# Modulated state-space block, output projection, two layer norms, squared-ReLU MLP

A Trainium2 kernel in Tile, and a series of changes to it. Each change is traced through the code, then its result is given.

The kernel modulates the input with AdaLN terms, runs a chunked state-space layer over 8 head groups and 8 chunks of 128 tokens, projects back to 1024 columns, and ends with a layer norm, a squared-ReLU MLP and a second layer norm. Large matmuls split each fp32 operand into a high and a low F32R part and sum three products in PSUM; `nc.scalar` or `nc.vector` makes the high part, and `nc.gpsimd` or `nc.vector` the low part. The gated state-space result goes through `y_dram` to `out_pass`, which gates the projection with `g1b` and adds it to `res`; `up` and `down` then add the MLP to `res`. Pools on both sides of SBUF are opened and closed by phase, and data dependencies and slot releases are ordered by semaphores that the scheduler places from the traced accesses. `issue_after` only adds an issue order on one engine.

## The inputs

The reference program's inputs, by name, type and shape:

~~~text
x: float32 [1, 1024, 1024]
c: float32 [1, 1024]
ada_w: float32 [1, 1024, 6144]
ada_b: float32 [1, 6144]
ln1_g: float32 [1, 1024]
ln1_b: float32 [1, 1024]
ln2_g: float32 [1, 1024]
ln2_b: float32 [1, 1024]
mlp_w1: float32 [1, 1024, 4096]
mlp_w2: float32 [1, 4096, 1024]
ssm_w_in: float32 [1, 1024, 6176]
ssm_conv_w: float32 [1, 4, 4096]
ssm_conv_b: float32 [1, 4096]
ssm_dt_bias: float32 [1, 32]
ssm_a_log: float32 [1, 32]
ssm_d: float32 [1, 32]
ssm_norm_w: float32 [1, 2048]
ssm_w_out: float32 [1, 2048, 1024]
attn_w_qkv: float32 [0, 1024, 3072]
attn_lq1: float32 [0, 64]
attn_lk1: float32 [0, 64]
attn_lq2: float32 [0, 64]
attn_lk2: float32 [0, 64]
attn_subln_w: float32 [0, 128]
attn_w_out: float32 [0, 1024, 1024]
~~~

## The kernel

This version passes the check below.

~~~python
import math
from contextlib import ExitStack
import concourse.bass as bass
import concourse.tile as tile
from concourse import mybir
from concourse.masks import make_identity
from concourse._compat import with_exitstack
F32 = mybir.dt.float32
F32R = mybir.dt.float32r
AF = mybir.ActivationFunctionType
ALU = mybir.AluOpType
PSUM = bass.MemoryType.PSUM
DRAM = bass.MemoryType.DRAM
P = 128
D = 1024
S = 1024
KT = D // P
NG = 8
HPG = 4
NH = 32
HD = 64
DI = 2048
FF = 4096
NF = FF // P
C = 128
NC = S // C
ALPHA = 2.0 ** 0.25
EPS = 1e-5
@with_exitstack
def trunk(ctx: ExitStack, tc: tile.TileContext, a: dict, out: bass.AP):
    nc = tc.nc
    vec, act, pool, pe, sp = nc.vector, nc.scalar, nc.gpsimd, nc.tensor, nc.sync
    dram = ctx.enter_context(tc.tile_pool(name="dram", bufs=1, space=DRAM))
    y_dram = [dram.tile([P, S], F32, name=f"y_dram{k}", tag=f"y_dram{k}") for k in range(DI // P)]
    a_dram = dram.tile([NC * NH, C], F32, name="a_dram")
    con = ctx.enter_context(tc.tile_pool(name="con", bufs=1))
    def const(shape, name, dt=F32):
        return con.tile(shape, dt, name=name, tag=name)
    phA = ExitStack()
    ca = phA.enter_context(tc.tile_pool(name="ca", bufs=1, reuse_waits="tile"))
    def consta(shape, name, dt=F32):
        return ca.tile(shape, dt, name=name, tag=name)
    c_sb = consta([P, KT], "c_sb")
    act.dma_start(c_sb, a["c"])
    adab = consta([P, 6, KT], "adab")
    act.dma_start(adab, a["ada_b_cols"])
    ident = const([P, P], "ident")
    make_identity(nc, ident)
    ones = consta([P, P], "ones")
    vec.memset(ones, 1.0)
    ones_r = consta([P, P], "ones_r", F32R)
    vec.tensor_copy(ones_r, ones)
    triu = consta([P, P], "triu")
    pool.affine_select(triu, ones, pattern=[[1, P]], compare_op=ALU.is_ge, fill=0.0, base=0, channel_multiplier=-1)
    trils = consta([P, P], "trils")
    pool.affine_select(trils, ones, pattern=[[-1, P]], compare_op=ALU.is_ge, fill=0.0, base=-1, channel_multiplier=1)
    ii = consta([P, 2, NH], "ii")
    vec.memset(ii, 0.0)
    for i in range(4):
        rows = slice(i * NH, (i + 1) * NH)
        vec.tensor_copy(ii[rows, i // 2, :], ident[rows, rows])
    eps_c = const([P, 1], "eps_c")
    vec.memset(eps_c, EPS)
    csil = consta([P, KT], "csil")
    act.activation(csil, c_sb, AF.Silu)
    mod2 = const([P, 2, KT], "mod2")
    g1b = const([P, D], "g1b")
    g2b = const([P, D], "g2b")
    ln1c = const([P, 2, KT], "ln1c")
    h2s = const([P, KT], "h2s")
    h2b = const([P, KT], "h2b")
    psm = ctx.enter_context(tc.tile_pool(name="psm", bufs=2, space=PSUM))
    mod1 = consta([P, KT, 2], "mod1")
    convw = consta([P, 32, 4], "convw")
    convb = consta([P, 32], "convb")
    dcol = consta([P, DI // P], "dcol")
    nwcol = consta([P, DI // P], "nwcol")
    dtb = consta([P, NH], "dtb")
    nega = consta([P, NH], "nega")
    dt = consta([P, NC, NH], "dt")
    acs = consta([P, NC, NH], "acs")
    wend = consta([P, NC, NH], "wend")
    dcb = consta([P, NC, NH], "dcb")
    hp = phA.enter_context(tc.tile_pool(name="hp", bufs=1, reuse_waits="tile"))
    hh = hp.tile([P, KT, S], F32R, name="hh", tag="hh")
    hl = hp.tile([P, KT, S], F32R, name="hl", tag="hl")
    wp = phA.enter_context(tc.tile_pool(name="wp", bufs=2, reuse_waits="tile"))
    queue = {}
    def load_behind(dst, src, what="head"):
        with tc.issue_after(queue[what]):
            sp.dma_start(dst, src)
    def high(src, hi, eng):
        return (act.copy if eng is act else eng.tensor_copy)(hi, src)
    def low(src, hi, lo, eng):
        eng.tensor_tensor(lo, src, hi.bitcast(F32), op=ALU.subtract)
    def split(src, hi, lo, e_hi, e_lo):
        high(src, hi, e_hi)
        low(src, hi, lo, e_lo)
    def passes(xh, xl, wh, wl):
        return ((wh, xh), (wl, xh), (wh, xl))
    def load_w(t):
        raw = wp.tile([P, KT, P], F32, name="wraw", tag="wraw", bufs=4)
        load_behind(raw, a["w_in"][t])
        hi = wp.tile([P, KT, P], F32R, name="whi", tag="whi")
        lo = wp.tile([P, KT, P], F32R, name="wlo", tag="wlo")
        split(raw, hi, lo, act, pool)
        return hi, lo
    def proj(t):
        hi, lo = load_w(t)
        ps = psm.tile([P, 2, 512], F32, name="mm", tag="mm")
        for hf in range(2):
            ts = slice(hf * 512, hf * 512 + 512)
            for k in range(KT):
                for i, (w_, x_) in enumerate(((hi, hh), (lo, hh), (hi, hl))):
                    pe.matmul(ps[:, hf, :], lhsT=w_[:, k, :], rhs=x_[:, k, ts],
                              start=(k == 0 and i == 0), stop=(k == KT - 1 and i == 2))
        return ps
    def conv(ps, ct, dst, tmp=None):
        src = ps.rearrange("p a b -> p (a b)")
        if tmp is None:
            act.activation(dst, src, AF.Identity, scale=convw[:, ct, 3:4], bias=convb[:, ct:ct + 1])
        else:
            act.copy(tmp, src)
            src = tmp
            vec.tensor_scalar(dst, src, convw[:, ct, 3:4], convb[:, ct:ct + 1], op0=ALU.mult, op1=ALU.add)
        for j in range(1, 4):
            vec.scalar_tensor_tensor(dst[:, j:S], src[:, 0:S - j], convw[:, ct, 3 - j:4 - j], dst[:, j:S],
                                     op0=ALU.mult, op1=ALU.add)
        act.activation(dst, dst, AF.Silu)
    sbA = ExitStack()
    gp = sbA.enter_context(tc.tile_pool(name="gp", bufs=2, side="right", reuse_waits="tile"))
    hd = ExitStack()
    psh = hd.enter_context(tc.tile_pool(name="psh", bufs=1, space=PSUM))
    hdp = hd.enter_context(tc.tile_pool(name="hdp", bufs=2, reuse_waits="tile"))
    hring = gp.tile([P, 2, S], F32, name="hring", tag="zt", bufs=1)
    hps = [psm.tile([P, 2, 512], F32, name="mm", tag="mm") for _ in range(2)]
    hps.append(psh.tile([P, 2, 512], F32, name="mmh", tag="mmh"))
    pd = psh.tile([4 * NH, 512], F32, name="pd", tag="pd")
    def head_mod(j):
        ada = hdp.tile([P, KT, 2 * P], F32, name="ada", tag="ada", bufs=3)
        for q in range(4 if j == 0 else 1):
            n = 2 if j == 0 else KT
            sp.dma_start(ada[:, q * n:(q + 1) * n, :], a["ada_a"][j][:, q * n:(q + 1) * n, :])
        xt = hdp.tile([P, S], F32, name="xt", tag="xt", bufs=3)
        sp.dma_start(xt, a["xT"][j])
        wr = hdp.tile([P, 3 * P], F32, name="wr", tag="wr")
        queue["head"] = sp.dma_start(wr, a["w_head"][j]).ins
        if j == 2:
            sp.dma_start(convw, a["conv_w"])
            sp.dma_start(convb, a["conv_b"])
        if j == 0:
            wdr = gp.tile([P, KT, NH], F32, name="wdr", tag="Bt")
            sp.dma_start(wdr, a["w_dt"])
            wd = hdp.tile([P, KT, 6 * NH], F32R, name="wd", tag="wd", bufs=1)
            zeros = consta([P, 2 * NH], "zeros")
            vec.memset(zeros, 0.0)
            for q in (0, 4):
                vec.tensor_copy(wd[:, :, q * NH:(q + 2) * NH], zeros.unsqueeze(1).broadcast_to([P, KT, 2 * NH]))
            split(wdr, wd[:, :, 2 * NH:3 * NH], wd[:, :, 3 * NH:4 * NH], vec, vec)
            queue["wd"] = wd
        wh = hdp.tile([P, 3 * P], F32R, name="wh", tag="wh")
        wl = hdp.tile([P, 3 * P], F32R, name="wl", tag="wl")
        split(wr, wh, wl, act, pool)
        acc = hdp.tile([P, 2, 2 * P], F32, name="macc", tag="macc")
        for k in range(KT):
            av_ = acc[:, k % 2, :]
            if k < 2:
                vec.tensor_scalar(av_, ada[:, k, :], csil[:, k:k + 1], None, op0=ALU.mult)
            else:
                vec.scalar_tensor_tensor(av_, ada[:, k, :], csil[:, k:k + 1], av_, op0=ALU.mult, op1=ALU.add)
        pm = psh.tile([P, 2], F32, name="pm", tag="pm")
        for i in range(2):
            for q in range(2):
                mm_ = pe.matmul(pm[:, i:i + 1], lhsT=acc[:, q, i * P:(i + 1) * P], rhs=ones[:, 0:1],
                                start=(q == 0), stop=(q == 1))
        queue["pm"] = mm_.ins
        vec.tensor_scalar(mod1[:, j, 0:1], pm[:, 0:1], adab[:, 1, j:j + 1], 1.0, op0=ALU.add, op1=ALU.add)
        vec.tensor_scalar(mod1[:, j, 1:2], pm[:, 1:2], adab[:, 0, j:j + 1], None, op0=ALU.add)
        hf32 = hring[:, j % 2, :]
        act.activation(hh[:, j, :], xt, AF.Identity, scale=mod1[:, j, 0:1], bias=mod1[:, j, 1:2])
        act.activation(hf32, xt, AF.Identity, scale=mod1[:, j, 0:1], bias=mod1[:, j, 1:2])
        (vec if j % 2 == 0 or j == KT - 1 else pool).tensor_tensor(hl[:, j, :], hf32, hh[:, j, :].bitcast(F32), op=ALU.subtract)
        return wh, wl
    def head_mm(j, w, lo):
        wh, wl = w
        wd = queue["wd"]
        for n in range(3):
            for hf in range(2):
                ts = slice(hf * 512, hf * 512 + 512)
                for w_, x_ in (((wh, hl), ) if lo else ((wh, hh), (wl, hh))):
                    pe.matmul(hps[n][:, hf, :], lhsT=w_[:, n * P:(n + 1) * P], rhs=x_[:, j, ts],
                              start=(j == 0 and w_ is wh and not lo), stop=(j == KT - 1 and lo))
        for hf in range(2):
            pe.matmul(pd, lhsT=wd[:, j, (2 - 2 * hf) * NH:(6 - 2 * hf) * NH],
                      rhs=(hl if lo else hh)[:, j, hf * 512:hf * 512 + 512],
                      start=(j == 0 and not lo and hf == 0), stop=(j == KT - 1 and lo and hf == 1))
    w = head_mod(0)
    for j in range(KT):
        head_mm(j, w, False)
        nxt = head_mod(j + 1) if j + 1 < KT else None
        with tc.issue_after(queue["pm"]):
            head_mm(j, w, True)
        w = nxt
    for dst, name in ((dcol, "d"), ):
        load_behind(dst[0:64, :], a["ssm_d"][0:1, :].partition_broadcast(64).squeeze(1))
        load_behind(dst[64:128, :], a["ssm_d"][1:2, :].partition_broadcast(64).squeeze(1))
    load_behind(nwcol, a["norm_w"])
    sp.dma_start(dtb, a["dt_bias"].partition_broadcast(P).squeeze(1))
    sp.dma_start(nega, a["a_log"].partition_broadcast(P).squeeze(1))
    load_behind(ln1c, a["ln1_cols"])
    def new_group():
        return dict(
            B=gp.tile([P, S], F32, name="Bt", tag="Bt"),
            C=gp.tile([P, S], F32, name="Ct", tag="Ct"),
            x=gp.tile([P, 2, S], F32, name="xs", tag="xs"),
            y=[None, None],
        )
    groups = [new_group()]
    for ps, ct, dst in zip(hps, (16, 24, 0), (groups[0]["B"], groups[0]["C"], groups[0]["x"][:, 0, :])):
        conv(ps, ct, dst, hdp.tile([P, S], F32, name="ctmp", tag="ada", bufs=3))
    dtv = hdp.tile([4 * NH, 512], F32, name="dtv", tag="xt", bufs=3)
    act.copy(dtv, pd)
    pdt = psh.tile([P, NC, NH], F32, name="pdt", tag="pm")
    for c in range(NC):
        pe.matmul(pdt[:, c, :], lhsT=dtv[:, (c % 4) * C:(c % 4 + 1) * C], rhs=ii[:, c // 4, :], start=True, stop=True)
    scr = hdp.tile([P, 8, NC, NH], F32, name="scr", tag="ada", bufs=3)
    names = []
    def small(name):
        names.append(name)
        return scr[:, len(names) - 1]
    v = small("v")
    vec.tensor_tensor(v, pdt, dtb.unsqueeze(1).broadcast_to([P, NC, NH]), op=ALU.add)
    e = small("e")
    vec.scalar_tensor_tensor(e, v, -1.0, v, op0=ALU.mult, op1=ALU.max)
    act.activation(e, e, AF.Exp, scale=-1.0)
    den = small("den")
    vec.tensor_scalar(den, e, 2.0, None, op0=ALU.add)
    vec.reciprocal(den, den)
    vec.tensor_tensor(e, e, den, op=ALU.mult)
    s2 = small("s2")
    vec.tensor_tensor(s2, e, e, op=ALU.mult)
    pl = small("pl")
    vec.tensor_scalar(pl, s2, 1.0 / 15.0, None, op0=ALU.mult)
    for q in (13, 11, 9, 7, 5, 3):
        vec.scalar_tensor_tensor(pl, pl, 1.0 / q, s2, op0=ALU.add, op1=ALU.mult)
    vec.scalar_tensor_tensor(pl, pl, 1.0, e, op0=ALU.add, op1=ALU.mult)
    vec.tensor_scalar(v, v, 0.0, None, op0=ALU.max)
    vec.scalar_tensor_tensor(dt, pl, 2.0, v, op0=ALU.mult, op1=ALU.add)
    act.activation(nega, nega, AF.Exp)
    av = small("av")
    vec.scalar_tensor_tensor(av, dt, -1.0, nega.unsqueeze(1).broadcast_to([P, NC, NH]), op0=ALU.mult, op1=ALU.mult)
    avf = av.rearrange("p a b -> p (a b)")
    for lhs, dst, fn in ((triu, acs, AF.Copy), (trils, wend, AF.Exp), (ones, dcb, AF.Exp)):
        pa = psh.tile([P, NC * NH], F32, name="pa", tag="pm")
        pe.matmul(pa, lhsT=lhs, rhs=avf, start=True, stop=True)
        if fn == AF.Copy:
            vec.tensor_copy(dst.rearrange("p a b -> p (a b)"), pa)
        else:
            act.activation(dst.rearrange("p a b -> p (a b)"), pa, fn)
    acsf = acs.rearrange("p a b -> p (a b)")
    pat = psh.tile([P, 2, P], F32, name="pat", tag="pm")
    for i in range(2):
        pe.transpose(pat[:, i, :], acsf[:, i * P:(i + 1) * P], identity=ident)
    at = scr[:, 7].rearrange("p a b -> p (a b)").rearrange("p (i l) -> p i l", i=2)
    vec.tensor_copy(at, pat)
    sp.dma_start(a_dram.rearrange("(i p) l -> p i l", p=P), at)
    hd.close()
    ssp = sbA.enter_context(tc.tile_pool(name="ssp", bufs=2, reuse_waits="tile"))
    pss = sbA.enter_context(tc.tile_pool(name="pss", bufs=1, space=PSUM, reuse_waits="tile"))
    def ssd_chunk(g, c):
        G = groups[g]
        ts = slice(c * C, (c + 1) * C)
        hs = slice(g * HPG, (g + 1) * HPG)
        last = c == NC - 1
        if c % 4 == 0:
            G["y"][c // 4] = ssp.tile([P, 2, 512], F32, name="y", tag="y", bufs=3)
        yt = G["y"][c // 4]
        ar = ssp.tile([P, HPG, C], F32, name="ar", tag="ar")
        r0 = c * NH + g * HPG
        sp.dma_start(ar, a_dram[r0:r0 + HPG, :].partition_broadcast(P))
        px = pss.tile([P, 512], F32, name="px", tag="px")
        pe.transpose(px[:, 0:P], G["x"][:, 0, ts], identity=ident)
        pe.transpose(px[:, P:2 * P], G["x"][:, 1, ts], identity=ident)
        if not last:
            pe.transpose(px[:, 2 * P:3 * P], G["B"][:, ts], identity=ident)
        pe.matmul(px[:, 3 * P:4 * P], lhsT=G["B"][:, ts], rhs=G["C"][:, ts], start=True, stop=True)
        X = ssp.tile([P, HPG, HD], F32, name="X", tag="X")
        vec.tensor_tensor(X, px[:, 0:2 * P].rearrange("p (h d) -> p h d", h=HPG),
                          dt[:, c, hs].unsqueeze(2).broadcast_to([P, HPG, HD]), op=ALU.mult)
        cbm = ssp.tile([P, C], F32, name="cbm", tag="cbm")
        vec.tensor_tensor(cbm, px[:, 3 * P:4 * P], triu, op=ALU.mult)
        if not last:
            bt = ssp.tile([P, P], F32, name="bt", tag="bt")
            act.copy(bt, px[:, 2 * P:3 * P])
            xd = ssp.tile([P, HPG, HD], F32, name="xd", tag="xd")
            vec.tensor_tensor(xd, X, wend[:, c, hs].unsqueeze(2).broadcast_to([P, HPG, HD]), op=ALU.mult)
        dec = ssp.tile([P, HPG, C], F32, name="dec", tag="dec")
        for h in range(HPG):
            vec.tensor_scalar(dec[:, h, :], ar[:, h, :], acs[:, c, g * HPG + h:g * HPG + h + 1], 0.0,
                              op0=ALU.subtract, op1=ALU.min)
        act.activation(dec, dec, AF.Exp)
        vec.tensor_tensor(dec, dec, cbm.unsqueeze(1).broadcast_to([P, HPG, C]), op=ALU.mult)
        if c > 0:
            ea = ssp.tile([P, HPG, C], F32, name="ea", tag="ea")
            act.activation(ea, ar, AF.Exp)
            pool.tensor_tensor(ea, ea, G["C"][:, ts].unsqueeze(1).broadcast_to([P, HPG, C]), op=ALU.mult)
        py = pss.tile([P, 2, C], F32, name="py", tag="py")
        H = G.get("H")
        for j in range(2):
            for i in range(2):
                h = 2 * j + i
                pe.matmul(py[i * HD:(i + 1) * HD, j, :], lhsT=X[:, h, :], rhs=dec[:, h, :],
                          start=True, stop=(c == 0))
            if c > 0:
                for i in range(2):
                    h = 2 * j + i
                    pe.matmul(py[i * HD:(i + 1) * HD, j, :], lhsT=H[:, h, :], rhs=ea[:, h, :],
                              start=False, stop=True)
        for j in range(2):
            o = (c % 4) * C
            vec.scalar_tensor_tensor(yt[:, j, o:o + C], G["x"][:, j, ts], dcol[:, 2 * g + j:2 * g + j + 1],
                                     py[:, j, :], op0=ALU.mult, op1=ALU.add)
        if not last:
            pst = pss.tile([P, HPG, HD], F32, name="pst", tag="pst")
            pe.matmul(pst.rearrange("p h d -> p (h d)"), lhsT=bt, rhs=xd.rearrange("p h d -> p (h d)"),
                      start=True, stop=True)
            hn = ssp.tile([P, HPG, HD], F32, name="hn", tag="hn")
            if c == 0:
                vec.tensor_copy(hn, pst)
            else:
                vec.tensor_tensor(hn, H, dcb[:, c, hs].unsqueeze(2).broadcast_to([P, HPG, HD]), op=ALU.mult)
                vec.tensor_tensor(hn, hn, pst, op=ALU.add)
            G["H"] = hn
    def gate(g, T):
        G = groups[g]
        yt = G["y"][T]
        ts = slice(T * 512, T * 512 + 512)
        gt = yt
        pool.tensor_tensor(gt, yt, G["z"][:, :, ts], op=ALU.mult)
        s0 = ssp.tile([P, 512], F32, name="s0", tag="s0")
        s1 = ssp.tile([P, 512], F32, name="s1", tag="s1")
        act.activation(s0, gt[:, 0, :], AF.Square)
        sq = act.activation(s1, gt[:, 1, :], AF.Square)
        with tc.issue_after(sq.ins):
            act.preload_act_table_set("natural_log_exp_and_others")
        vec.tensor_tensor(s0, s0, s1, op=ALU.add)
        sh = ssp.tile([P, 512], F32R, name="sh", tag="sh")
        sl = ssp.tile([P, 512], F32R, name="sl", tag="sl")
        split(s0, sh, sl, vec, vec)
        pr = pss.tile([P, 512], F32, name="pr", tag="pr")
        pe.matmul(pr, lhsT=ones_r, rhs=sh, start=True, stop=False)
        pe.matmul(pr, lhsT=ones_r, rhs=sl, start=False, stop=True)
        m = ssp.tile([P, 512], F32, name="m", tag="s1")
        vec.tensor_scalar(m, pr, 1.0 / 256.0, EPS, op0=ALU.mult, op1=ALU.add)
        r = ssp.tile([P, 512], F32, name="r", tag="sl")
        act.activation(r, m, AF.Ln)
        act.activation(r, r, AF.Exp, scale=-0.5)
        q = ssp.tile([P, 512], F32, name="q", tag="s0")
        act.activation(q, r, AF.Square)
        vec.tensor_tensor(q, m, q, op=ALU.mult)
        vec.scalar_tensor_tensor(r, q, 3.0, r, op0=ALU.subtract, op1=ALU.mult)
        for j in range(2):
            vec.scalar_tensor_tensor(gt[:, j, :], gt[:, j, :], nwcol[:, 2 * g + j:2 * g + j + 1], r,
                                     op0=ALU.mult, op1=ALU.mult)
            sp.dma_start(y_dram[2 * g + j][:, ts], gt[:, j, :])
    def mods_block(b):
        acc = ssp.tile([P, 512], F32, name="mac", tag="mac", bufs=1)
        for kq in range(4):
            ad = ssp.tile([P, 2, 512], F32, name="adr", tag="adr", bufs=1)
            sp.dma_start(ad, a["ada_r"][b, kq])
            for i in range(2):
                k = kq * 2 + i
                if k == 0:
                    vec.tensor_scalar(acc, ad[:, 0, :], csil[:, 0:1], None, op0=ALU.mult)
                else:
                    vec.scalar_tensor_tensor(acc, ad[:, i, :], csil[:, k:k + 1], acc, op0=ALU.mult, op1=ALU.add)
        pm = pss.tile([P, 512], F32, name="pmr", tag="pr")
        if b < 4:
            for i in range(4):
                pe.matmul(pm[:, i:i + 1], lhsT=acc[:, i * P:(i + 1) * P], rhs=ones[:, 0:1], start=True, stop=True)
            w, o = b // 2, (b % 2) * 4
            vec.tensor_tensor(mod2[:, w, o:o + 4], pm[:, 0:4], adab[:, 3 + w, o:o + 4], op=ALU.add)
        else:
            pe.matmul(pm, lhsT=ones, rhs=acc, start=True, stop=True)
            dst = (g1b if b < 6 else g2b)[:, (b % 2) * 512:(b % 2) * 512 + 512]
            vec.tensor_tensor(dst, pm, dst, op=ALU.add)
    load_behind(g1b, a["ada_b_rows"][0:1, :].partition_broadcast(P).squeeze(1))
    load_behind(g2b, a["ada_b_rows"][1:2, :].partition_broadcast(P).squeeze(1))
    vec.tensor_scalar(nwcol, nwcol, -0.5, None, op0=ALU.mult)
    def emit_z(g, j):
        if j == 0:
            groups[g]["z"] = gp.tile([P, 2, S], F32, name="zt", tag="zt", bufs=1)
        ps = proj(2 * g + j)
        act.activation(groups[g]["z"][:, j, :], ps.rearrange("p a b -> p (a b)"), AF.Silu)
    work = []
    def pop(n):
        for _ in range(min(n, len(work))):
            work.pop(0)()
    debt = 0.0
    slots = []
    for g in range(NG):
        slots += [("B", g, 0), ("C", g, 0), ("x", g, 0), ("x", g, 1)]
        if g > 0:
            slots += [("z", g - 1, 0), ("z", g - 1, 1)]
    slots += [("z", NG - 1, 0), ("z", NG - 1, 1)]
    slots = slots[3:]
    for n, (kind, g, j) in enumerate(slots):
        if kind == "B":
            groups.append(new_group())
        if kind == "z":
            emit_z(g, j)
            if j == 1:
                work += [lambda g=g: gate(g, 0), lambda g=g: gate(g, 1)]
        else:
            base = {"B": 32 + g, "C": 40 + g, "x": 16 + 2 * g + j}[kind]
            ps = proj(base)
            conv(ps, base - 16, groups[g]["x"][:, j, :] if kind == "x" else groups[g][kind])
            if kind == "x" and j == 1:
                work += [lambda g=g, c=c: ssd_chunk(g, c) for c in range(NC)]
        if n % 5 == 0 and n // 5 < 8:
            mods_block(n // 5)
        debt += 2.0 if g == NG - 1 else 10.0 / 6.0
        pop(int(debt))
        debt -= int(debt)
    pop(len(work))
    sbA_close = sbA.close
    sbA_close()
    phA.close()
    ps2 = ctx.enter_context(tc.tile_pool(name="ps2", bufs=2, space=PSUM, reuse_waits="tile"))
    per = ctx.enter_context(tc.tile_pool(name="per", bufs=1, side="right", reuse_waits="tile"))
    h2h = per.tile([P, KT, S], F32R, name="h2h", tag="h2h")
    h2l = per.tile([P, KT, S], F32R, name="h2l", tag="h2l")
    res = per.tile([P, NC, D], F32, name="res", tag="res")
    def rstd_of(pl_, var, n, nm):
        m = pl_.tile([P, n], F32, name="rm" + nm, tag="rm" + nm)
        vec.tensor_scalar(m, var, EPS, None, op0=ALU.add)
        r = pl_.tile([P, n], F32, name="rr" + nm, tag="rr" + nm)
        act.activation(r, m, AF.Ln)
        act.activation(r, r, AF.Exp, scale=-0.5)
        q = pl_.tile([P, n], F32, name="rq" + nm, tag="rq" + nm)
        vec.tensor_tensor(q, r, r, op=ALU.mult)
        vec.tensor_tensor(q, q, m, op=ALU.mult)
        vec.tensor_scalar(q, q, -0.5, 1.5, op0=ALU.mult, op1=ALU.add)
        vec.tensor_tensor(r, r, q, op=ALU.mult)
        return r
    def stats(pl_, src, mv, nm):
        st = pl_.tile([P, 2, 6], F32, name="st" + nm, tag="st" + nm)
        for i in range(2):
            vec.bn_stats(st[:, i, :], src[:, i * 512:(i + 1) * 512])
        vec.bn_aggr(mv, st.rearrange("p a b -> p (a b)"))
    lnp = ctx.enter_context(tc.tile_pool(name="lnp", bufs=1, reuse_waits="tile"))
    lg = lnp.tile([P, D], F32, name="lg", tag="lg")
    lbb = lnp.tile([P, D], F32, name="lbb", tag="lbb")
    ob = ExitStack()
    ob_pool = ob.enter_context(tc.tile_pool(name="ob", bufs=2, side="right", reuse_waits="tile"))
    yp0 = ExitStack()
    yp0_pool = yp0.enter_context(tc.tile_pool(name="yp0", bufs=1, reuse_waits="tile"))
    vec.scalar_tensor_tensor(h2s, mod2[:, 1, :], 1.0, ln1c[:, 0, :], op0=ALU.add, op1=ALU.mult)
    vec.scalar_tensor_tensor(h2b, mod2[:, 1, :], 1.0, ln1c[:, 1, :], op0=ALU.add, op1=ALU.mult)
    vec.tensor_tensor(h2b, h2b, mod2[:, 0, :], op=ALU.add)
    def ln1(T, sts):
        mv = lnp.tile([P, 4, 2], F32, name="mv", tag="mv")
        for t in range(4):
            vec.bn_aggr(mv[:, t, :], sts[t].rearrange("p a b -> p (a b)"))
        r = rstd_of(lnp, mv[:, :, 1], 4, "1")
        for t in range(4):
            row = res[:, T * 4 + t, :]
            vec.tensor_scalar(row, row, mv[:, t, 0:1], r[:, t:t + 1], op0=ALU.subtract, op1=ALU.mult)
        ts = slice(T * 512, T * 512 + 512)
        for k in range(KT):
            if k % 2 == 0:
                pt = ps2.tile([P, 2, 512], F32, name="mm2", tag="mm2")
            for t in range(4):
                pe.transpose(pt[:, k % 2, t * P:(t + 1) * P], res[:, T * 4 + t, k * P:(k + 1) * P], identity=ident)
            h2 = lnp.tile([P, 512], F32, name="h2", tag="h2", bufs=2)
            act.activation(h2, pt[:, k % 2, :], AF.Identity, scale=h2s[:, k:k + 1], bias=h2b[:, k:k + 1])
            queue["h2"] = high(h2, h2h[:, k, ts], vec).ins
            low(h2, h2h[:, k, ts], h2l[:, k, ts], vec if k % 2 == 0 else pool)
    def residual(T):
        for t in range(4):
            row = res[:, T * 4 + t, :]
            vec.tensor_tensor(row, row, lg, op=ALU.mult)
            vec.tensor_tensor(row, row, lbb, op=ALU.add)
    KL = 2
    def y_tiles(T, k, yp):
        if T == 1 and k < KT:
            return h2h[:, k, 512:1024], h2l[:, k, 512:1024]
        return [yp.tile([P, 512], F32R, name=f"y{i}_{k}", tag=f"y{i}_{k}") for i in range(2)]
    def out_pass(T, Dh, yt, yp, sts):
        ds_ = slice(Dh * 512, Dh * 512 + 512)
        po = [psm.tile([P, 2, 512], F32, name="mm", tag="mm") if Dh == 0 else
              ps2.tile([P, 2, 512], F32, name="mm2", tag="mm2") for _ in range(2)]
        ws = []
        for k in range(16):
            wr = ob_pool.tile([P, 512], F32, name="owr", tag="owr", bufs=3)
            queue["w"] = sp.dma_start(wr, a["w_out"][k][:, ds_]).ins
            if Dh == 0:
                yr = ob_pool.tile([P, 512], F32, name="yr", tag="yr")
                sp.dma_start(yr, y_dram[k][:, T * 512:T * 512 + 512])
            wh = ob_pool.tile([P, 512], F32R, name="owh", tag="owh", bufs=3)
            wl = ob_pool.tile([P, 512], F32R, name="owl", tag="owl", bufs=3)
            hi_eng = vec if T == 0 and Dh == 0 and k < 3 else act
            if T == 1 and Dh == 1:
                vec.tensor_tensor(wr, wr, g1b[:, ds_], op=ALU.mult)
            high(wr, wh, hi_eng)
            if Dh == 0:
                yt.append(y_tiles(T, k, yp))
                first = high(yr, yt[k][0], hi_eng)
            if hi_eng is vec:
                with tc.issue_after(first.ins):
                    low(wr, wh, wl, vec)
            else:
                low(wr, wh, wl, pool)
            if Dh == 0:
                low(yr, yt[k][0], yt[k][1], vec)
            ws.append((wh, wl))
            ks = [k] if k < 16 - KL else range(16 - KL, 16) if k == 15 else []
            for t in range(4):
                sl = slice(t * P, (t + 1) * P)
                for k_ in ks:
                    (wh_, wl_), (yh_, yl_) = ws[k_], yt[k_]
                    for i, (l_, r_) in enumerate(((yh_, wh_), (yh_, wl_), (yl_, wh_))):
                        pe.matmul(po[t // 2][:, t % 2, :], lhsT=l_[:, sl], rhs=r_,
                                  start=(k_ == 0 and i == 0), stop=(k_ == 15 and i == 2))
            if Dh == 0 and k % 4 == 0:
                t = T * 4 + k // 4
                load_behind(res[:, t, :], a["x"][t], "w")
        for t in range(4):
            tm = po[t // 2][:, t % 2, :]
            if not (T == 1 and Dh == 1):
                tm = ob_pool.tile([P, 512], F32, name="tm", tag="tm", bufs=2)
                vec.tensor_tensor(tm, po[t // 2][:, t % 2, :], g1b[:, ds_], op=ALU.mult)
            row = res[:, T * 4 + t, ds_]
            vec.scalar_tensor_tensor(row, row, ALPHA, tm, op0=ALU.mult, op1=ALU.add)
            if Dh == 0:
                sts.append(lnp.tile([P, 2, 6], F32, name="st1", tag="st1", bufs=8))
            vec.bn_stats(sts[t][:, Dh, :], row)
    yt, sts = [], []
    out_pass(0, 0, yt, yp0_pool, sts)
    out_pass(0, 1, yt, yp0_pool, sts)
    load_behind(lg, a["ln_rows"][0:1, :].partition_broadcast(P).squeeze(1), "w")
    load_behind(lbb, a["ln_rows"][1:2, :].partition_broadcast(P).squeeze(1), "w")
    vec.tensor_scalar(lg, lg, ALPHA, None, op0=ALU.mult)
    vec.tensor_scalar(lbb, lbb, ALPHA, None, op0=ALU.mult)
    yp0.close()
    mpa = ctx.enter_context(tc.tile_pool(name="mpa", bufs=2, reuse_waits="tile"))
    def load1(f):
        w1r = mpa.tile([P, KT, P], F32, name="w1r", tag="w1r")
        sp.dma_start(w1r, a["w1"][f])
        wh = mpa.tile([P, KT, P], F32R, name="w1h", tag="w1h")
        wl = mpa.tile([P, KT, P], F32R, name="w1l", tag="w1l")
        split(w1r, wh, wl, act, pool)
        return wh, wl
    ln1(0, sts)
    residual(0)
    with tc.tile_pool(name="yp1", bufs=1, reuse_waits="tile") as yp1:
        yt, sts = [], []
        out_pass(1, 0, yt, yp1, sts)
        w1s = [load1(0), load1(1)]
        out_pass(1, 1, yt, yp1, sts)
    ob.close()
    mp = ctx.enter_context(tc.tile_pool(name="mp", bufs=2, reuse_waits="tile"))
    u = {}
    w2 = {}
    def load2(f, eng=vec):
        w2r = mp.tile([P, D], F32, name="w2r", tag="w2r")
        sp.dma_start(w2r, a["w2"][f])
        eng.tensor_tensor(w2r, w2r, g2b, op=ALU.mult)
        if f < NF - 1:
            w2h = mp.tile([P, D], F32R, name="w2h", tag="w2h", bufs=3)
            w2l = mp.tile([P, D], F32R, name="w2l", tag="w2l", bufs=3)
        else:
            w2h = mpa.tile([P, D], F32R, name="w1h", tag="w1h")
            w2l = mpa.tile([P, D], F32R, name="w1l", tag="w1l")
        split(w2r, w2h, w2l, act, pool)
        w2[f] = (w2h, w2l)
    def up(f, w1, halves):
        wh, wl = w1
        n = len(halves)
        ps = psm.tile([P, 2, 512], F32, name="mm", tag="mm")
        for hf in halves:
            ts = slice(hf * 512, hf * 512 + 512)
            for k in range(KT):
                for i, (w_, x_) in enumerate(((wh, h2h), (wl, h2h), (wh, h2l))):
                    pe.matmul(ps[:, hf, :], lhsT=w_[:, k, :], rhs=x_[:, k, ts],
                              start=(k == 0 and i == 0), stop=(k == KT - 1 and i == 2))
        if halves[0] == 0:
            pl_, tg = (mp, ("uh", "ul")) if f < NF - 1 else (mpa, ("w1h", "w1l"))
            u[f] = [pl_.tile([P, S], F32R, name=t_, tag=t_, bufs=3 if f < NF - 1 else 2) for t_ in tg]
        r = mp.tile([P, S], F32, name="r", tag="r")
        cs = slice(halves[0] * 512, halves[-1] * 512 + 512)
        act.activation(r[:, cs], ps[:, halves[0]:halves[-1] + 1, :].rearrange("p a b -> p (a b)"), AF.Relu)
        early = halves == (0,)
        if early:
            act.activation(r[:, cs], r[:, cs], AF.Square)
        else:
            vec.tensor_tensor(r[:, cs], r[:, cs], r[:, cs], op=ALU.mult)
        split(r[:, cs], u[f][0][:, cs], u[f][1][:, cs], act, pool if early else vec)
    def down(fs, toks, final=False):
        for t in toks:
            sl = slice(t * P, (t + 1) * P)
            po = ps2.tile([P, 2, 512], F32, name="mm2", tag="mm2")
            for n, f in enumerate(fs):
                (uh, ul), (w2h, w2l) = u[f], w2[f]
                for Dh in range(2):
                    ds_ = slice(Dh * 512, Dh * 512 + 512)
                    for i, (l_, r_) in enumerate(((uh, w2h), (uh, w2l), (ul, w2h))):
                        pe.matmul(po[:, Dh, :], lhsT=l_[:, sl], rhs=r_[:, ds_],
                                  start=(n == 0 and i == 0), stop=(n == len(fs) - 1 and i == 2))
            row = res[:, t, :]
            vec.tensor_tensor(row, row, po.rearrange("p a b -> p (a b)"), op=ALU.add)
            if final:
                mv = mp.tile([P, 2], F32, name="mv2", tag="mv2")
                stats(mp, row, mv, "2")
                r = rstd_of(mp, mv[:, 1:2], 1, "2")
                if t % 2 == 0 and t < NC - 2:
                    mr = mp.tile([P, 1], F32, name="mr", tag="mr")
                    vec.scalar_tensor_tensor(mr, mv[:, 0:1], -1.0, r, op0=ALU.mult, op1=ALU.mult)
                    act.activation(row, row, AF.Identity, scale=r, bias=mr)
                    pool.tensor_tensor(row, row, lg, op=ALU.mult)
                    pool.tensor_tensor(row, row, lbb, op=ALU.add)
                else:
                    vec.scalar_tensor_tensor(row, row, mv[:, 0:1], lg, op0=ALU.subtract, op1=ALU.mult)
                    vec.scalar_tensor_tensor(row, row, r, lbb, op0=ALU.mult, op1=ALU.add)
                sp.dma_start(out[t], row)
    def load(f):
        w = load1(f)
        load2(f)
        return w
    both, lo4, hi4 = (0, 1), range(4), range(4, 8)
    ln1(1, sts)
    load2(0, pool)
    load2(1, pool)
    up(0, w1s[0], (0,))
    up(1, w1s[1], (0,))
    down((0, 1), lo4)
    up(0, w1s[0], (1,))
    up(1, w1s[1], (1,))
    residual(1)
    sp.dma_start(lg, a["ln_rows"][2:3, :].partition_broadcast(P).squeeze(1))
    sp.dma_start(lbb, a["ln_rows"][3:4, :].partition_broadcast(P).squeeze(1))
    up(2, load(2), both)
    down((0, 1), hi4)
    for f in range(3, NF):
        up(f, load(f), both)
        if f % 2 == 0 and f < NF - 2:
            down((f - 2, f - 1), range(NC))
    down((NF - 4, NF - 3, NF - 2, NF - 1), range(NC), final=True)
def kernel(**inputs):
    import numpy as np
    import concourse.bacc as _bacc
    import concourse.tile as _tile
    from concourse import mybir as _mybir
    from concourse.bass_utils import run_bass_kernel_spmd as _run
    g = {k: np.asarray(v) for k, v in inputs.items()}
    x = g["x"][0]
    ada_w, ada_b = g["ada_w"][0], g["ada_b"][0].reshape(6, D)
    aw = ada_w.reshape(KT, P, 6, D)
    ada_a = aw[:, :, [1, 0], :].reshape(KT, P, 2, KT, P).transpose(3, 1, 0, 2, 4).reshape(KT, P, KT, 2 * P)
    ada_r = aw[:, :, [3, 4, 2, 5], :].reshape(4, 2, P, 8, 512).transpose(3, 0, 2, 1, 4)
    w_in = g["ssm_w_in"][0]
    wt = w_in[:, :6144].reshape(KT, P, 48, P).transpose(2, 1, 0, 3)
    arrays = {
        "xT": x.T.reshape(KT, P, S),
        "x": x.reshape(NC, P, D),
        "c": g["c"][0].reshape(KT, P).T,
        "ada_a": ada_a,
        "ada_r": ada_r,
        "ada_b_cols": ada_b.reshape(6, KT, P).transpose(2, 0, 1),
        "ada_b_rows": ada_b[[2, 5]],
        "w_in": wt,
        "w_head": wt[[32, 40, 16]].transpose(2, 1, 0, 3).reshape(KT, P, 3 * P),
        "w_dt": w_in[:, 6144:].reshape(KT, P, NH).transpose(1, 0, 2),
        "conv_w": g["ssm_conv_w"][0].reshape(4, 32, P).transpose(2, 1, 0),
        "conv_b": g["ssm_conv_b"][0].reshape(32, P).T,
        "ssm_d": g["ssm_d"][0].reshape(16, 2).T,
        "norm_w": g["ssm_norm_w"][0].reshape(16, P).T,
        "dt_bias": g["ssm_dt_bias"][0].reshape(1, NH),
        "a_log": g["ssm_a_log"][0].reshape(1, NH),
        "w_out": g["ssm_w_out"][0].reshape(16, P, D),
        "ln1_cols": np.stack([g["ln1_g"][0], g["ln1_b"][0]]).reshape(2, KT, P).transpose(2, 0, 1),
        "ln_rows": np.stack([g["ln1_g"][0], g["ln1_b"][0], g["ln2_g"][0], g["ln2_b"][0]]),
        "w1": g["mlp_w1"][0].reshape(KT, P, NF, P).transpose(2, 1, 0, 3),
        "w2": g["mlp_w2"][0].reshape(NF, P, D),
    }
    nc = _bacc.Bacc("TRN2", target_bir_lowering=False, num_devices=1)
    feeds, aps = {}, {}
    for name, arr in arrays.items():
        arr = np.ascontiguousarray(arr)
        feeds[f"in_{name}_dram"] = arr
        aps[name] = nc.dram_tensor(f"in_{name}_dram", arr.shape, _mybir.dt.from_np(arr.dtype), kind="ExternalInput").ap()
    out = nc.dram_tensor("out_0_dram", (NC, P, D), F32, kind="ExternalOutput").ap()
    with _tile.TileContext(nc, schedule_with_timeline_sim=True) as tc:
        trunk(tc, aps, out)
    r = _run(nc, [feeds], core_ids=[0])
    return r.results[0]["out_0_dram"].reshape(1, S, D)
~~~

## The check

Each version is built for the chip and then run in the instruction-level simulator with its race detector on. The run must end, and the outputs must be finite and agree with the reference within bounds. A version can fail by a data race (a PSUM bank conflict among them), a semaphore race, a deadlock, NaN or inf, wrong values, a read of memory that it has not written, or a refusal by the build. The simulator fills memory that was never written with NaN and refuses most reads of bytes that still belong to an earlier tile. Tile gives a tile its slot at its first write; tiles of one tag take their slots in the order in which the code first writes them, while other ready work may be reordered; a deadlock over slots is found when the kernel is built.

## Change 1, to the kernel above

~~~diff
--- before.py
+++ after.py
@@ -537,11 +537,11 @@
             vec.bn_stats(sts[t][:, Dh, :], row)
     yt, sts = [], []
     out_pass(0, 0, yt, yp0_pool, sts)
-    out_pass(0, 1, yt, yp0_pool, sts)
-    load_behind(lg, a["ln_rows"][0:1, :].partition_broadcast(P).squeeze(1), "w")
-    load_behind(lbb, a["ln_rows"][1:2, :].partition_broadcast(P).squeeze(1), "w")
+    sp.dma_start(lg, a["ln_rows"][0:1, :].partition_broadcast(P).squeeze(1))
+    sp.dma_start(lbb, a["ln_rows"][1:2, :].partition_broadcast(P).squeeze(1))
     vec.tensor_scalar(lg, lg, ALPHA, None, op0=ALU.mult)
     vec.tensor_scalar(lbb, lbb, ALPHA, None, op0=ALU.mult)
+    out_pass(0, 1, yt, yp0_pool, sts)
     yp0.close()
     mpa = ctx.enter_context(tc.tile_pool(name="mpa", bufs=2, reuse_waits="tile"))
     def load1(f):
@@ -590,12 +590,8 @@
         r = mp.tile([P, S], F32, name="r", tag="r")
         cs = slice(halves[0] * 512, halves[-1] * 512 + 512)
         act.activation(r[:, cs], ps[:, halves[0]:halves[-1] + 1, :].rearrange("p a b -> p (a b)"), AF.Relu)
-        early = halves == (0,)
-        if early:
-            act.activation(r[:, cs], r[:, cs], AF.Square)
-        else:
-            vec.tensor_tensor(r[:, cs], r[:, cs], r[:, cs], op=ALU.mult)
-        split(r[:, cs], u[f][0][:, cs], u[f][1][:, cs], act, pool if early else vec)
+        vec.tensor_tensor(r[:, cs], r[:, cs], r[:, cs], op=ALU.mult)
+        split(r[:, cs], u[f][0][:, cs], u[f][1][:, cs], act, vec)
     def down(fs, toks, final=False):
         for t in toks:
             sl = slice(t * P, (t + 1) * P)
~~~

The change issues the loads and ALPHA scalings of lg and lbb before out_pass(0, 1) with plain sp.dma_start, and has up square r and form the low part on nc.vector for every halves. Two things are to be checked: whether lg and lbb take their bytes only after earlier tiles release them and stay ALPHA-scaled until residual(0), and whether up touches only written columns cs of r.

`lg` and `lbb` are first written by the two `sp.dma_start` calls, so they take their `lnp` bytes there. `sbA_close()` and `phA.close()` stand earlier, and every access to the tiles of those pools is traced before the loads. Each load waits for the accessors of the tiles whose bytes it takes, and none of them needs anything traced later, so the wait ends. Each tile is multiplied by `ALPHA` once. `out_pass(0, 1)` uses `wr`, `yt`, `g1b`, `res` and `po`, never `lg` or `lbb`. The next writes of the two tiles are the loads of rows 2 and 3, traced after `residual(1)`, so both `residual` calls read scaled values.

In `up`, `cs` is 0:512 for `(0,)`, 512:1024 for `(1,)` and 0:1024 for `both`. The `AF.Relu` activation writes exactly `r[:, cs]`, and the square and `split` read exactly that range. `down((0, 1), lo4)` reads `u` columns 0:512, filled by the `(0,)` calls. The `hi4` call reads 512:1024 after the `(1,)` calls. No unwritten column is read.

Verdict: it passes the check.

Result: the version passed the check.

## Change 2, to the kernel above

~~~diff
--- before.py
+++ after.py
@@ -54,11 +54,9 @@
     pool.affine_select(triu, ones, pattern=[[1, P]], compare_op=ALU.is_ge, fill=0.0, base=0, channel_multiplier=-1)
     trils = consta([P, P], "trils")
     pool.affine_select(trils, ones, pattern=[[-1, P]], compare_op=ALU.is_ge, fill=0.0, base=-1, channel_multiplier=1)
-    ii = consta([P, 2, NH], "ii")
-    vec.memset(ii, 0.0)
+    ii = consta([P, NH], "ii")
     for i in range(4):
-        rows = slice(i * NH, (i + 1) * NH)
-        vec.tensor_copy(ii[rows, i // 2, :], ident[rows, rows])
+        vec.tensor_copy(ii[i * NH:(i + 1) * NH, :], ident[i * NH:(i + 1) * NH, i * NH:(i + 1) * NH])
     eps_c = const([P, 1], "eps_c")
     vec.memset(eps_c, EPS)
     csil = consta([P, KT], "csil")
@@ -153,9 +151,9 @@
             sp.dma_start(wdr, a["w_dt"])
             wd = hdp.tile([P, KT, 6 * NH], F32R, name="wd", tag="wd", bufs=1)
             zeros = consta([P, 2 * NH], "zeros")
-            vec.memset(zeros, 0.0)
+            pool.memset(zeros, 0.0)
             for q in (0, 4):
-                vec.tensor_copy(wd[:, :, q * NH:(q + 2) * NH], zeros.unsqueeze(1).broadcast_to([P, KT, 2 * NH]))
+                pool.tensor_copy(wd[:, :, q * NH:(q + 2) * NH], zeros.unsqueeze(1).broadcast_to([P, KT, 2 * NH]))
             split(wdr, wd[:, :, 2 * NH:3 * NH], wd[:, :, 3 * NH:4 * NH], vec, vec)
             queue["wd"] = wd
         wh = hdp.tile([P, 3 * P], F32R, name="wh", tag="wh")
@@ -222,7 +220,8 @@
     act.copy(dtv, pd)
     pdt = psh.tile([P, NC, NH], F32, name="pdt", tag="pm")
     for c in range(NC):
-        pe.matmul(pdt[:, c, :], lhsT=dtv[:, (c % 4) * C:(c % 4 + 1) * C], rhs=ii[:, c // 4, :], start=True, stop=True)
+        rows = slice(c // 4 * 2 * NH, (c // 4 + 1) * 2 * NH)
+        pe.matmul(pdt[:, c, :], lhsT=dtv[rows, (c % 4) * C:(c % 4 + 1) * C], rhs=ii[rows, :], start=True, stop=True)
     scr = hdp.tile([P, 8, NC, NH], F32, name="scr", tag="ada", bufs=3)
     names = []
     def small(name):
~~~

The change shrinks ii to [P, NH], contracts each pdt matmul over 64 rows of dtv, and fills the zero blocks of wd from nc.gpsimd. Two things are to be checked: whether the rows slice of dtv and ii holds all terms of chunk c and both row groups may write the bank of pdt, and whether the zero blocks of wd are complete before head_mm reads them.

For `hf == 0` the matmul into `pd` uses columns 64:192 of `wd`, for `hf == 1` columns 0:128. Rows 0-63 of `dtv` therefore hold the high and low products of tokens 0-511, and rows 64-127 those of tokens 512-1023. `rows` is 0:64 for `c < 4` and 64:128 after, and `ii[rows, :]` is two stacked identities, so each slice holds all terms.

`pdt` is 8 * 32 fp32, 1024 bytes per partition, inside one 2 KiB bank. Each matmul writes 32 columns on all 128 partitions. The operands of `c == 3` start at partition 0 and those of `c == 4` at partition 64, which makes them different row tiles. The Trainium skill's page "PSUM — Partial Sum Buffer" says that different row tiles may not write one bank and quadrant together, and that software must order them. Disjoint columns do not help, and only queue order separates these two calls.

The zero blocks are sound: `pool.memset`, then two copies, each a tracked producer for `head_mm`. The race is on the bank of `pdt`.

Verdict: it fails with a data race.

Result: the version failed with a data race.

~~~text
PsumBankConflict: PSUM bank conflict (core 0): PE WRITE(pdt_602) and the earlier PE WRITE(pdt_602) both use PSUM bank 7, partitions 0-31, and nothing orders them: the earlier instruction is PE instruction #224 and engine PE is only synchronized with PE instructions through #208. PSUM collision: two Tensor Engine matmuls from different row tiles (stationary operands at SBUF partitions 0 and 64, tiling mode 64x128) write the same PSUM bank quadrant (partitions 0-127 and 0-127) without ordering. The PE array runs different row tiles of one tiling mode concurrently; on trn2 this is NRT error 1004 (PSUM_COLLISION) at 4 or more fp32 columns per matmul and silently wrong sums at 1-2 columns. Order the two with a semaphore wait, or put them on different banks. (neuron-cc's scheduler fences such pairs, in a pass concourse does not run; Tile serializes the accesses to each PSUM bank.)
[cut]
~~~

## Change 3, on top of change 1

~~~diff
--- before.py
+++ after.py
@@ -526,10 +526,8 @@
                 t = T * 4 + k // 4
                 load_behind(res[:, t, :], a["x"][t], "w")
         for t in range(4):
-            tm = po[t // 2][:, t % 2, :]
-            if not (T == 1 and Dh == 1):
-                tm = ob_pool.tile([P, 512], F32, name="tm", tag="tm", bufs=2)
-                vec.tensor_tensor(tm, po[t // 2][:, t % 2, :], g1b[:, ds_], op=ALU.mult)
+            tm = ob_pool.tile([P, 512], F32, name="tm", tag="tm", bufs=2)
+            vec.tensor_tensor(tm, po[t // 2][:, t % 2, :], g1b[:, ds_], op=ALU.mult)
             row = res[:, T * 4 + t, ds_]
             vec.scalar_tensor_tensor(row, row, ALPHA, tm, op0=ALU.mult, op1=ALU.add)
             if Dh == 0:
@@ -537,11 +535,11 @@
             vec.bn_stats(sts[t][:, Dh, :], row)
     yt, sts = [], []
     out_pass(0, 0, yt, yp0_pool, sts)
-    sp.dma_start(lg, a["ln_rows"][0:1, :].partition_broadcast(P).squeeze(1))
-    sp.dma_start(lbb, a["ln_rows"][1:2, :].partition_broadcast(P).squeeze(1))
+    out_pass(0, 1, yt, yp0_pool, sts)
+    load_behind(lg, a["ln_rows"][0:1, :].partition_broadcast(P).squeeze(1), "w")
+    load_behind(lbb, a["ln_rows"][1:2, :].partition_broadcast(P).squeeze(1), "w")
     vec.tensor_scalar(lg, lg, ALPHA, None, op0=ALU.mult)
     vec.tensor_scalar(lbb, lbb, ALPHA, None, op0=ALU.mult)
-    out_pass(0, 1, yt, yp0_pool, sts)
     yp0.close()
     mpa = ctx.enter_context(tc.tile_pool(name="mpa", bufs=2, reuse_waits="tile"))
     def load1(f):
~~~

The change makes out_pass multiply every PSUM result by g1b into tm, and moves the loads of lg and lbb back behind out_pass(0, 1) through load_behind. Two things are to be checked: whether every product added to res, that of out_pass(1, 1) included, carries g1b exactly once, and whether lg and lbb are loaded and scaled by ALPHA before residual(0) reads them.

`out_pass` runs for `(T, Dh)` = (0, 0), (0, 1), (1, 0) and (1, 1). In the first three `wr` is split as loaded, and the new lines multiply the PSUM result by `g1b[:, ds_]` once.

In (1, 1) the line `vec.tensor_tensor(wr, wr, g1b[:, ds_], op=ALU.mult)` under `if T == 1 and Dh == 1:` still stands above `high(wr, wh, hi_eng)`. Its `wh` and `wl` already carry `g1b` in every output column, so `po` does as well. The version it starts from took `tm` straight from `po` there. Now `tm` is multiplied again, and `res` receives the square of `g1b`. This hits `res[:, 4:8, 512:1024]`, that is tokens 512-1023 in columns 512-1023. `vec.bn_stats` then measures those columns, so `ln1(1, sts)` also normalises the other columns of these tokens wrongly.

The loads of `lg` and `lbb` follow the last `owr` load of `out_pass(0, 1)` through `queue["w"]`. Both tiles are scaled before `ln1(0, sts)` and `residual(0)` are traced, so this place holds. The outputs of the second 512 tokens are wrong.

Verdict: it gives wrong values.

Result: the version gave wrong values.

~~~text
output 0 (1, 1024, 1024): relative error 6.328e-01 (under 2e-2 is asked for); farthest at (0, 997, 840): 43.74287414550781 for -36.285953521728516
~~~

## Change 4, to the kernel above

~~~diff
--- before.py
+++ after.py
@@ -153,9 +153,9 @@
             sp.dma_start(wdr, a["w_dt"])
             wd = hdp.tile([P, KT, 6 * NH], F32R, name="wd", tag="wd", bufs=1)
             zeros = consta([P, 2 * NH], "zeros")
-            vec.memset(zeros, 0.0)
+            pool.memset(zeros, 0.0)
             for q in (0, 4):
-                vec.tensor_copy(wd[:, :, q * NH:(q + 2) * NH], zeros.unsqueeze(1).broadcast_to([P, KT, 2 * NH]))
+                pool.tensor_copy(wd[:, :, q * NH:(q + 2) * NH], zeros.unsqueeze(1).broadcast_to([P, KT, 2 * NH]))
             split(wdr, wd[:, :, 2 * NH:3 * NH], wd[:, :, 3 * NH:4 * NH], vec, vec)
             queue["wd"] = wd
         wh = hdp.tile([P, 3 * P], F32R, name="wh", tag="wh")
~~~

The change moves the memset of zeros and the two copies that fill the outer blocks of wd from nc.vector to nc.gpsimd. Two things are to be checked: whether each pool.tensor_copy reads zeros only after pool.memset has completed, and whether the matmuls into pd in head_mm wait for both the nc.gpsimd and the nc.vector writes of wd.

`pool.memset(zeros, 0.0)` writes all 128 partitions of `zeros`, and each `pool.tensor_copy` reads them. The scheduler tracks this read after write on the tile. The Trainium skill's page "GPSIMD Engine Reference" states that consecutive Pool instructions are no barrier between Q7 cores, and that core k serves its own 16 partitions. Here every partition is read by the core that wrote it, since the broadcast runs along the free dimension only. All three instructions touch SBUF, which `nc.gpsimd` can access.

The copies fill columns 0:64 and 128:192 of `wd`, and `split` on `nc.vector` fills 64:96 and 96:128, so the 192 columns are each written once, for all `KT` blocks. In `head_mm` the matmul for `hf == 0` reads 64:192 and that for `hf == 1` reads 0:128. Each range covers one zero block and both `nc.vector` blocks. `head_mod(0)` is traced before the first `head_mm`, so each matmul has tracked producers on both engines. `wd` has one slot and is written only at `j == 0`, so nothing replaces it during the loop.

Verdict: it passes the check.

Result: the version passed the check.

## Change 5, to the kernel above

~~~diff
--- before.py
+++ after.py
@@ -499,21 +499,12 @@
                 sp.dma_start(yr, y_dram[k][:, T * 512:T * 512 + 512])
             wh = ob_pool.tile([P, 512], F32R, name="owh", tag="owh", bufs=3)
             wl = ob_pool.tile([P, 512], F32R, name="owl", tag="owl", bufs=3)
-            hi_eng = vec if T == 0 and Dh == 0 and k < 3 else act
-            if T == 1 and Dh == 1:
-                vec.tensor_tensor(wr, wr, g1b[:, ds_], op=ALU.mult)
-            high(wr, wh, hi_eng)
+            hi_eng = vec if T == 0 and Dh == 0 and k < 2 else act
+            split(wr, wh, wl, hi_eng, vec if hi_eng is vec else pool)
+            ws.append((wh, wl))
             if Dh == 0:
                 yt.append(y_tiles(T, k, yp))
-                first = high(yr, yt[k][0], hi_eng)
-            if hi_eng is vec:
-                with tc.issue_after(first.ins):
-                    low(wr, wh, wl, vec)
-            else:
-                low(wr, wh, wl, pool)
-            if Dh == 0:
-                low(yr, yt[k][0], yt[k][1], vec)
-            ws.append((wh, wl))
+                split(yr, yt[k][0], yt[k][1], hi_eng, vec)
             ks = [k] if k < 16 - KL else range(16 - KL, 16) if k == 15 else []
             for t in range(4):
                 sl = slice(t * P, (t + 1) * P)
~~~

The change rewrites weight and y splitting in out_pass as two split calls, uses nc.vector for the high parts only while k < 2, and drops the issue_after block and the g1b product on wr. Two things are to be checked: whether owh, owl and the y tiles are written in an order their slots allow, and whether every product added to res carries g1b exactly once.

`owh` and `owl` have 3 slots each and are written in rising `k`, one of each per trip. The matmuls for `k` below 14 use their pair at once, and trip 15 uses pairs 14 and 15, so two pairs are held at most. Each y tile has its own tag or, for `T == 1` with `k < KT`, a slice of `h2h` and `h2l`. `split` writes each high part before the low part that reads it. The slots allow this order.

`out_pass` runs four times. For (0, 0), (0, 1) and (1, 0) the condition `if not (T == 1 and Dh == 1):` holds and `tm` is the PSUM result times `g1b[:, ds_]`, one factor. For (1, 1) `tm` remains `po[t // 2][:, t % 2, :]`. Its `wr` now goes into `split` as loaded, so neither the weights nor the result carry `g1b`.

The ungated product is added to `res[:, 4:8, 512:1024]`, tokens 512-1023 in columns 512-1023. `g1b` holds a bias row plus the `csil` product, not ones. The same columns enter `vec.bn_stats`, so `ln1(1, sts)` spreads the error over those tokens and the outputs are wrong.

Verdict: it gives wrong values.

Result: the version gave wrong values.

~~~text
output 0 (1, 1024, 1024): relative error 8.451e-01 (under 2e-2 is asked for); farthest at (0, 927, 821): 41.07619857788086 for -40.22132110595703
~~~
